# A change to a kernel

A Trainium2 kernel in raw Bass. Each change is traced through the code before it is run; then its result is given, and at the end why.

## The inputs

From the reference program:

~~~python
D_MODEL = 1024
BATCH = 1
SEQ = 512
DEPTH = 1
DEC_BATCH = 8
DEC_SEQ = 1
PAST_LEN = 256
PAGE_SIZE = 128
N_META = 16
MIX_WIDTH = D_MODEL
H_M = 4
D_V_M = MIX_WIDTH // 2 // H_M
D_QK_M = D_V_M // 2
H_DA = 4
D_V_DA = MIX_WIDTH // 2 // H_DA
D_QK_DA = D_V_DA // 2
CHUNK = 128
Q_BLOCK = 128
N_GROUPS = 4
EXPERTS_PER_GROUP = 8
N_EXPERTS = N_GROUPS * EXPERTS_PER_GROUP
TOP_K_IN_GROUP = 2
D_EXPERT = D_MODEL // 4
EPS = 1e-6
FORGET_BIAS = 3.0
PROJ_SIZES = (H_M * D_QK_M, H_M * D_QK_M, H_M * D_V_M, H_M * D_V_M, H_M, H_M,
              H_DA * 2 * D_QK_DA, H_DA * 2 * D_QK_DA, H_DA * D_V_DA)
PROJ_WIDTH = sum(PROJ_SIZES)
kernel_name = 'hymba_mlstm_diffattn_hmoe_step'
~~~

The reference program's inputs, by name, type and shape:

~~~text
x_prompt: float32 [1, 512, 1024]
x_sample: float32 [8, 1, 1024]
cache_k: float32 [1, 20, 128, 4, 128]
cache_v: float32 [1, 20, 128, 4, 128]
state_C: float32 [1, 8, 4, 128, 64]
state_n: float32 [1, 8, 4, 64]
state_m: float32 [1, 8, 4]
page_table: int32 [8, 2]
meta_tokens: float32 [16, 1024]
norm_mix: float32 [1, 1024]
w_in: float32 [1, 1024, 3080]
b_gates: float32 [1, 8]
head_norm_m: float32 [1, 128]
lambda_q1: float32 [1, 64]
lambda_k1: float32 [1, 64]
lambda_q2: float32 [1, 64]
lambda_k2: float32 [1, 64]
head_norm_da: float32 [1, 128]
w_out: float32 [1, 1024, 1024]
norm_ffn: float32 [1, 1024]
w_group: float32 [1, 1024, 4]
b_group: float32 [1, 4]
w_router: float32 [1, 1024, 32]
b_router: float32 [1, 32]
w_gate_e: float32 [1, 32, 1024, 256]
w_up_e: float32 [1, 32, 1024, 256]
w_down_e: float32 [1, 32, 256, 1024]
norm_final: float32 [1024]
~~~

## The kernel

This version passes the check below. Parts that the changes do not touch are left out, as marked.

~~~python
import math
from contextlib import ExitStack
import concourse.bass as bass
from concourse import mybir
D = 1024
SEQ = 512
NMETA = 16
NDEC = 8
PAST = 256
PAGE = 128
NPAGES = PAST // PAGE
NPOOL = 20
H = 4
DQ = 64
DV = 128
# ... lines 16 to 19 left out
KC = D // 128
# ... lines 21 to 53 left out
W_COLS = dict(mqk=0, mv=512, mo=1024, gates=1536, dq=1544, dk=2056, dv=2568)
BLOCKS = ["dv", "dq", "dk", "mqk", "mv", "mo", "wo0", "wo1"]
PROJ = BLOCKS[:6]
FEATURE = ("dq", "dk", "mqk")
UNITS = [(j, h) for j in (4, 0, 1, 2, 3) for h in range(H)]
def nrows(j):
    return 128 if j < NT else N4
# ... lines 61 to 67 stand in the diff
    def block(b):
        items = [("acc", b, m) for m in range(4)] + [("small", b)]
        if b != "dv" and b != "mo":
            items += [("ft", b)]
        if b == "dk":
# ... lines 73 to 77 left out
    order += block("dq") + [("gates",)]
    for m in range(4):
        order += [dk[m], ("decscore", 2 * m), ("decscore", 2 * m + 1)] + ([("rowexp",)] if m == 1 else [])
    mqk, mv, mo = block("mqk"), block("mv"), block("mo")
    halves = lambda items: [part for i in items for part in ([("pre",) + i[1:], i] if i[0] == "acc" else [i])]
# ... lines 83 to 86 left out
    order += dk[4:5] + a[:1] + dk[5:] + [("rows",)]
# ... lines 88 to 92 left out
    for u, work in zip(UNITS, beside):
        if prev:
            order.append(("tp",) + prev)
        order.append(("qk",) + u)
        if summed is not None:
            order.append(("ona", summed))
        order += work
        if normed is not None:
            order.append(("oa", normed))
        normed, summed = summed, None
        if prev:
            order.append(("pv",) + prev)
            whole += [prev[0]] if prev[1] == H - 1 else []
        if ("decsel",) in order and whole and u != UNITS[-1]:
            summed = whole.pop(0)
            order.append(("hsa", summed))
        prev = u
    order += [("oa", normed)] if normed is not None else []
    inner = tuple(i[1] for i in order if i[0] == "hsa")
# ... lines 112 to 117 left out
    order += [("decay", 0)] + more() + [("tp",) + prev, ("mqk_s", 0)] + more() + [("pv",) + prev] + norm("hsa")
    order += [("decay", 1), ("mpa", 0)] + gate() + more() + [("mqk_s", 1)] + norm("ona") + more() + [("mpb", 0), ("decay", 2)]
    order += norm("oa") + gate() + more() + [("mpa", 1)] + gate() + more() + [("mqk_s", 2)] + gate() + more()
    order += [("mpb", 1), ("decay", 3), ("mdec1",)] + more() + [("mpa", 2)] + gate() + more() + [("mqk_s", 3), ("wsk",)] + more()
    order += [("mpb", 2)] + gate() + more() + [("mpa", 3)] + more() + [("mpb", 3)] + more()
    order += [("hs", 0), ("hs", 1), ("on", 0)] + more() + [("hs", 2), ("on", 1), ("mdec2",), ("ot", 0)] + gate()
    for j in range(NTILES):
        order += [(k, j + d) for k, d in (("hs", 3), ("on", 2), ("ot", 1)) if j + d < NTILES]
        norm = [("rt", j - 1), ("xn", j - 1)] if j else []
        order += norm + [("wo", j, 0)] if j == T4 else [("wo", j, 0)] + norm
        order += [("wo", j, 1)] if j < T4 else []
        order += (gate() if j < 2 else []) + (gate() if j < 1 else [])
        order += [("logit", j - 1)] if j else []
        order += [("mdec3",)] if j == 2 else []
    assert not list(fill) and not list(sig)
    order += [("rt", T4), ("xn", T4), ("logit", T4), ("cfin", 0), ("rank",), ("cfin", 1), ("invert",), ("order",), ("weights",)]
    order += [("cfin", 2)]
# ... lines 135 to 140 left out
def banks_of(item):
    kind = item[0]
    if kind == "xt":
        return ("Sa",) if item[1] % 2 == 0 else ("Sb",)
    if kind == "acc":
        return ("a%d" % (item[2] % 2),)
    if kind in ("wo", "wa"):
        return ("a%d" % item[2],)
    if kind == "small":
        return (small_bank(item[1]),)
    if kind == "tp":
        return ("t", "m") if item[1] < NT else ("m",)
    if kind == "tok":
        return ("pt"[item[2] % 2],)
    if kind == "cfin":
        return ("Sa",) if item[1] == 2 else ()
    if kind == "rt":
        return ("Sb" if item[1] < T4 else "Sa",)
    return {"ot": ("Sa",), "gates": ("t", "p"), "ft": ("p",),
            "rct": ("t",), "decsm": ("t",), "dect": ("p",), "decmix": ("t",), "decmix2": ("p",), "decsel": ("t",), "qk": ("Sa", "Sb"), "pv": ("p",),
            "mqk_s": ("Sa", "Sb"), "mpa": ("t",), "mpb": ("p",), "oa": ("t",), "mdec2": ("t",),
            "logit": ("t",), "rank": ("p",), "invert": ("t",)}.get(kind, ())
def fillings():
    count, nth = {}, {}
    for item in ORDER:
# ... lines 166 to 181 left out
def build(nc, x_prompt, x_sample, cache_k, cache_v, state_C, state_n, state_m, page_table, meta_tokens,
# ... lines 183 to 189 left out
    with ctx:
        def sb(name, shape, dt=f32):
            return ctx.enter_context(nc.sbuf_tensor(name, shape, dt))
        def sem(name):
            return ctx.enter_context(nc.semaphore(name))
        def dram(name, shape):
            return nc.dram_tensor(name, shape, f32, kind="Internal").ap()
        tok_rows = dram("tok_rows", (TOK, D))
        x_rows = dram("x_rows", (TOK, D))
        out_rows, end_rows = dram("out_rows", (2 * SECOND, D)), dram("end_rows", (2 * SECOND, D))
# ... lines 200 to 205 left out
        XHT = sb("XHT", [128, 2 * NTILES * D + KC * TOK])
        X = XHT[:, 0:NTILES * D].rearrange("p (j d) -> p j d", d=D)
        HO = XHT[:, NTILES * D:2 * NTILES * D].rearrange("p (j d) -> p j d", d=D)
        hT = XHT[:, 2 * NTILES * D:].rearrange("p (k t) -> p k t", t=TOK)
# ... lines 210 to 212 left out
        MVA = sb("MVA", [128, NTILES, H, DV + 1])
        MO = sb("MO", [128, NTILES, H * DV])
        MK = sb("MK", [128, NTILES, H * DQ])
        ident, ones, tri = sb("ident", [128, 128]), sb("ones", [128, 128]), sb("tri", [128, 128])
        maskneg = sb("maskneg", [128, 128])
        gm, gda = sb("gm", [128, DV]), sb("gda", [128, DV])
        gmix, gffn = sb("gmix", [128, KC]), sb("gffn", [128, KC])
        wr = sb("wr", [128, KC, NGRP + NEXP])
        wg = sb("wg", [128, KC, 36])
# ... lines 222 to 226 left out
        ss, rr = sb("ss", [128, 16]), sb("rr", [128, 16])
        ss8, rr8 = sb("ss8", [128, NTILES, 8]), sb("rr8", [128, NTILES, 8])
        RC = sb("RC", [128, NTILES, 68])
# ... lines 230 to 251 left out
        Wd = sb("Wd", [128, NPAGES, 32])
        dcol = sb("dcol", [64, 8])
        padT = sb("padT", [128, H, N4])
        qk64 = sb("qk64", [64, 2, DQ])
        dr = sb("dr", [N4, 64])
        dqT = FT[:, 0:4 * TOK].rearrange("p (m t) -> p m t", t=TOK)
# ... lines 258 to 264 stand in the diff
        GB = SC[:, 0:H * TOK].rearrange("p (h t) -> p h t", t=TOK)
        WTs = [(SC[:, o:o + 1280], SC[0:NMETA, o + 1280:o + 1280 + TOK]) for o in (2208, 4040)]
        P2 = [SC[:, o:o + 2 * 528].rearrange("p (m s) -> p m s", m=2) for o in (2208, 4040)]
        AT = SC[:, 5096:5096 + 640].rearrange("p (b t) -> p b t", t=128)
        R = SC[:, 4040:4040 + TOK]
        junk = SC[:, 0:D]
        hoflat = HO[:, 3:5, :].rearrange("p a b -> p (a b)")
# ... lines 272 to 277 left out
        gfin = MK[:, :, :].rearrange("p a b -> p (a b)")[:, 0:D]
        kring = [MO[:, n, :] for n in range(5)]
        qring = [MVA[:, n, :, :].rearrange("p h d -> p (h d)")[:, 0:512] for n in range(NTILES)] + [kring[4]]
        vring = kring[:4] + [HO[:, n, 0:512] for n in range(4)]
# ... lines 282 to 284 left out
        sqd, junk2 = dvflat[:, 0:D], dvflat[:, D:2 * D]
        bank = [ctx.enter_context(nc.psum_tensor("bank%d" % n, [128, 512], f32)) for n in (0, 1)]
        Sps = ctx.enter_context(nc.psum_tensor("scores", [128, 2, 1024], f32))
        pt_, pp_ = (ctx.enter_context(nc.psum_tensor(n, [128, 512], f32)) for n in ("bank_t", "bank_p"))
        PS = {"a0": bank[0], "a1": bank[1], "t": pt_, "p": pp_, "m": Sps[:, 1, 896:1024]}
        filled = {b: sem("filled_" + b) for b in ("a0", "a1", "Sa", "Sb", "t", "p", "m")}
        freed = {b: sem("freed_" + b) for b in ("a0", "a1", "Sa", "Sb", "t", "p", "m")}
# ... lines 292 to 298 stand in the diff
        squares = sem("squares")
        rsq = sem("rsq")
        sums_ready = sem("sums_ready")
        hn_ready = sem("hn_ready")
        act_step, dve_step, pool_step = (sem(n) for n in ("act_step", "dve_step", "pool_step"))
# ... lines 304 to 353 left out
        Wdn = [e[:, 4096:6144].rearrange("p (f n) -> p f n", n=D) for e in eslot]
        XG = [DVt[:, 0:2, :].rearrange("p a b -> p (a b)"), DVt[:, 2:4, :].rearrange("p a b -> p (a b)")]
        mvflat = MVA[:, :, :, :].rearrange("p a b c -> p (a b c)")
        YO = [mvflat[:, 0:D], mvflat[:, D:2 * D]]
        hflat = XHT[:, 2 * NTILES * D:]
# ... lines 359 to 361 left out
        aT = [a.rearrange("p (f t) -> p f t", t=128)
              for a in (FT[:, 6144:6400], MK[:, :, :].rearrange("p a b -> p (a b)")[:, D:D + 256])]
# ... lines 364 to 415 left out
        YG = [WS[:, 3 * D * j:3 * D * j + 2 * D].rearrange("p (c d) -> p c d", c=2) for j in range(NT)]
        XE = [WS[:, 3 * D * j + 2 * D:3 * D * (j + 1)] for j in range(NT)] + [moflat[:, 2052:2116]]
# ... lines 418 to 424 left out
        def before(eng, item, b):
            if NTH[item, b]:
                eng.wait_ge(freed[b.rstrip("2")], NTH[item, b])
        def after(eng, item, b):
            eng.wait_ge(filled[b.rstrip("2")], NTH[item, b] + 1)
        def drained(eng, item, b):
            eng.wait_ge(freed[b.rstrip("2")], NTH[item, b] + 1)
        def late_bank(j, half):
            if j >= 2:
                return Sps[:, j - 2, 512 * half:512 * half + 512]
            return (bank, (pt_, pp_))[j][half][:, :]
        def spread(rows, first):
            return rows[first:first + NDEC].rearrange("b (s d) -> (b s) d", d=64)
        def reuse(eng, done, turns):
            if not (isinstance(turns, int) and turns == 0):
                eng.wait_ge(done, turns)
        def count(kind, *rest):
            n = 0
            for item in ORDER:
                if item[0] == kind:
                    n += 1
                    if item[1:] == rest:
# ... lines 447 to 459 left out
        UIDX = {u: n for n, u in enumerate(UNITS)}
        block = ctx.enter_context(nc.Block())
        @block.sync
        def _(sp):
            small = [(gffn[:, :], norm_ffn[0].rearrange("(p k) -> p k", k=KC)),
                     (bgi[:, :], b_gates[0, 0:H].rearrange("(h a) -> h a", a=1)),
                     (bgf[:, :], b_gates[0, H:2 * H].rearrange("(h a) -> h a", a=1)),
                     (wr[:, :, 0:NGRP], w_group[0].rearrange("(p k) n -> p k n", k=KC)),
                     (wr[:, :, NGRP:], w_router[0].rearrange("(p k) n -> p k n", k=KC)),
# ... lines 469 to 476 left out
            def load_x(j):
                sp.dma_start(X[:, j, :], x_prompt[0, 128 * j:128 * (j + 1), :]).then_inc(x_in[j], 16)
            def load_block(n):
                b = BLOCKS[n]
                if n >= 3:
                    sp.wait_ge(block_used, n - 2)
# ... lines 483 to 489 stand in the diff
                sp.dma_start(Wgu[w][:, 1], w_up_e[0, e].rearrange("(p k) n -> p k n", k=KC)).then_inc(up_in[w // 2], 16)
            def down(w, e):
                sp.dma_start(Wdn[w], w_down_e[0, e].rearrange("(p f) n -> p f n", f=FC)).then_inc(dn_in[w // 2], 16)
            for j in range(2):
                load_x(j)
            load_block(0)
            for j in range(2, NT):
                load_x(j)
            sp.wait_ge(pad_zeroed, 1)
# ... lines 499 to 505 stand in the diff
            load_block(2)
            for item in ORDER:
                kind = item[0]
                if kind == "small" and PROJ.index(item[1]) + 3 < len(BLOCKS):
                    load_block(PROJ.index(item[1]) + 3)
                if kind == "small":
# ... lines 512 to 527 left out
                    elif item[1] == "dv":
# ... lines 529 to 590 left out
                elif last_half(item):
# ... lines 592 to 595 left out
                    sp.dma_start(x_rows[128 * j:128 * j + nrows(j)], X[0:nrows(j), j, :]).then_inc(x_out, 16)
                    if j == 2:
                        drained(sp, ("rt", 1), "Sb")
                        gate(4, 4)
                    elif j == T4:
                        drained(sp, ("rt", 3), "Sb")
                        up(4, 4)
                elif kind == "xn":
# ... lines 604 to 607 left out
                    sp.dma_start(tok_rows[128 * j:128 * j + nrows(j)], HO[0:nrows(j), j, :]).then_inc(xrow_out, 16)
# ... lines 609 to 663 left out
            def further_pair(i):
                ids = [sp.value_load(TE[0:1, bass.DynSlice(2 * i + u, 1)], min_val=0, max_val=NEXP - 1) for u in range(2)]
                second = more - (2 * i + 1)
                def both(load, signal):
# ... lines 668 to 670 left out
                    with sp.If(second < 1):
                        sp.nop().then_inc(signal[0], 16)
# ... lines 673 to 705 left out
        def _(pool):
            steps = [0]
            def link(ins):
                steps[0] += 1
                ins.then_inc(pool_step, 1)
# ... lines 711 to 721 stand in the diff
                for m, o in ((mask1, 0), (mask2, 16)):
                    link(pool.memset(m[:, :], 0.0))
                    for g in range(4):
                        link(pool.affine_select(out=m[:, :], in_=m[:, :], compare_op=ALU.not_equal, fill=1.0,
                                                base=-(36 * g + o), pattern=[[-1, H]], channel_multiplier=1))
# ... lines 727 to 731 left out
                pool.nop().then_inc(sel_made, 1)
            def rsqrt(dst, src, width, wait_sem, wait_val):
                pool.wait_ge(wait_sem, wait_val)
                link(pool.tensor_scalar(dst, src, 1.0 / width, EPS, ALU.mult, ALU.add))
# ... lines 736 to 739 left out
            for j in range(NTILES):
                n = nrows(j)
                rsqrt(rr[0:n, j:j + 1], ss[0:n, j:j + 1], D, squares, j + 1)
# ... lines 743 to 767 left out
            pool.nop().then_inc(const_made, 1)
# ... lines 769 to 789 left out
            for item in ORDER:
                kind = item[0]
                if kind == "decay":
# ... lines 793 to 802 left out
                    if h == H - 1:
                        pool.wait_ge(mixed, len(UNITS))
                        link(pool.memset(maskneg[:, :], 0.0))
                        pool.nop().then_inc(sel_made, 1)
# ... lines 807 to 834 left out
            def few_masks():
# ... lines 836 to 842 left out
                pool.nop().then_inc(sel_made, 1)
# ... lines 844 to 854 left out
                pool.nop().then_inc(sel_made, 1)
# ... lines 856 to 892 left out
            pool.nop().then_inc(all_out, 1)
            for k, j in enumerate(LASTLY):
                rsqrt(rr[:, 10 + j:11 + j], ss[:, (15 if j == T4 else 10 + j):][:, 0:1], D, fsq, k + 1 + (k >= LASTLY.index(T4)))
        @block.scalar
        def _(act):
            steps = [0]
            def link(ins):
                steps[0] += 1
# ... lines 901 to 907 stand in the diff
                act.wait_ge(x_in[j], 16 if j < NT else 32)
                if j:
                    act.wait_ge(squares, j)
                act.activation(junk[0:n, :], X[0:n, j, :], ACT.Square, accum_out=ss[0:n, j:j + 1]).then_inc(squares, 1)
            def copy(dst, src, scale=1.0):
                return act.activation(dst, src, ACT.Copy, scale=scale)
            for item in ORDER:
                kind = item[0]
                if kind == "gates":
# ... lines 917 to 929 left out
                    link(act.activation(rE[:, :], rE[:, :], ACT.Exp, scale=-1.0))
                    act.activation(rE[:, :], rE[:, :], ACT.Ln, bias=1.0).then_inc(rows_ln, 1)
                elif kind == "acc":
                    b, m = item[1:]
                    if (b, m) == ("dq", 1):
                        g = w_in[0].rearrange("(p k) n -> p k n", k=KC)[:, :, W_COLS["gates"]:W_COLS["gates"] + 8]
                        act.wait_ge(wg_zeroed, 1)
# ... lines 937 to 939 left out
                    src = PS["a%d" % (m % 2)]
                    if b in FEATURE:
                        scale = DQ ** -0.5 if b == "dq" or (b == "mqk" and m >= 2) else 1.0
                        ins = copy(feat[b][:, m, 0:512], src[:, :], scale)
                    elif b == "dv":
                        ins = copy(DVt[:, m, :], src[:, :])
                    elif b == "mv":
                        if m == 0:
                            act.wait_ge(page_used, len(DEC))
                        ins = copy(MVA[:, m, :, 0:DV], src[:, :].rearrange("p (h d) -> p h d", d=DV))
                    else:
                        if m == 0:
                            after(act, ("decsel",), "t")
                        ins = act.activation(MO[:, m, :], src[:, :], ACT.Exp, scale=-1.0)
                    ins.then_inc(freed["a%d" % (m % 2)], 1)
                elif kind == "small":
# ... lines 956 to 958 left out
                    for u in range(2):
                        src = PS[r][64 * u:64 * u + N4, 0:256]
                        cols = slice(256 * u, 256 * u + 256)
                        if b == "dq":
                            ins = copy(tokst[0][0:N4, cols], src, DQ ** -0.5)
                        elif b == "dk":
                            ins = copy(tokst[1][0:N4, cols], src)
                        elif b == "mqk":
                            ins = copy(MK[0:N4, T4, :], src, DQ ** -0.5) if u else copy(MQ4, src)
                        elif b == "dv":
                            ins = copy(DVt[0:N4, T4, cols], src)
                        elif b == "mv":
                            ins = copy(MVA[0:N4, T4, 2 * u:2 * u + 2, 0:DV], src.rearrange("p (h d) -> p h d", d=DV))
                        else:
                            ins = act.activation(MO[0:N4, T4, cols], src, ACT.Exp, scale=-1.0)
                    ins.then_inc(freed[r], 1)
                elif kind == "ft":
                    b = item[1]
                    after(act, item, "p")
                    src = PS["p"][:, 0:4 * N4].rearrange("p (m t) -> p m t", t=N4)
                    copy(vT4[:, :, :] if b == "mv" else feat[b][:, :, 512:TOK], src).then_inc(freed["p"], 1)
# ... lines 980 to 988 left out
                elif kind == "rowexp":
# ... lines 990 to 992 left out
                    act.activation(R[64:64 + H, :], rM[:, :], ACT.Exp, scale=-1.0).then_inc(rows_exp, 1)
# ... lines 994 to 1003 left out
                elif kind == "qk":
# ... lines 1005 to 1012 left out
                    act.activation(P[0:n, 1, 0:w], Sps[0:n, 1, 0:w], ACT.Exp, bias=sums[0:n, 1:2],
                                   accum_out=sums[0:n, 3:4]).then_inc(freed["Sb"], 1)
# ... lines 1015 to 1023 left out
                elif kind == "pv":
# ... lines 1025 to 1032 left out
                    act.activation(HO[0:n, j, 512 + DV * h:512 + DV * (h + 1)], PS["p"][0:n, 0:DV], ACT.Copy,
                                   scale=rsum[0:n, UIDX[j, h]:UIDX[j, h] + 1]).then_inc(freed["p"], 1)
                elif kind == "decay":
# ... lines 1036 to 1041 left out
                    for i in range(NT):
                        act.activation(WT[:, OFF[i]:OFF[i] + 512 - 128 * i], GB[:, h, N4 + 128 * i:TOK], ACT.Exp,
                                       scale=-1.0, bias=RC[:, i, h:h + 1])
# ... lines 1045 to 1047 left out
                elif kind == "mdec1":
                    act.wait_ge(dm_ready, 1)
                    act.activation(dr[S0:N4, 8:16], dr[S0:N4, 16:24], ACT.Exp).then_inc(dm_exp, 1)
                    act.activation(dr[S0:N4, 24:28], dr[S0:N4, 4:8], ACT.Exp, scale=-1.0).then_inc(dm_exp, 1)
                elif item == ("cfin", 2):
                    after(act, item, "Sa")
                    copy(cfin, Sps[:, 0, 0:H * DQ].rearrange("p (h d) -> p h d", d=DQ))
                    copy(nfin, Sps[0:1, 0, 256:512]).then_inc(freed["Sa"], 1)
# ... lines 1056 to 1103 left out
            def first_half(i):
# ... lines 1105 to 1108 left out
                copy(YO[s][:, 0:512], Sps[:, 0, 0:512]).then_inc(y0, 1)
                if i == STATIC - 1:
                    copy(YO[s][:, 512:1024], Sps[:, 0, 512:1024]).then_inc(y1, 1)
            act.wait_ge(table_ready, 1)
            for i in range(STATIC):
# ... lines 1114 to 1121 left out
                copy(aT[s], Sps[:, 1, 512:768].rearrange("p (f t) -> p f t", t=128)).then_inc(at_evac, 1)
            first_half(STATIC - 1)
            def further_pair(i):
# ... lines 1125 to 1127 left out
                copy(aT[0], Sps[:, 1, 512:768].rearrange("p (f t) -> p f t", t=128)).then_inc(at_evac, 1)
                act.wait_ge(dn_filled, i + STATIC)
                copy(Yfar[:, 0:512], Sps[:, 0, 0:512]).then_inc(y0, 1)
# ... lines 1131 to 1140 left out
        def _(dve):
# ... lines 1142 to 1147 left out
            v.memset(X[0:N4, T4, :], 0.0).then_inc(pad_zeroed, 1)
            v.memset(wg[:, :, :], 0.0).then_inc(wg_zeroed, 1)
            link(v.memset(R[:, :], 0.0))
            link(v.memset(padT[:, :, :], 0.0))
            def transposed(item, src_banks, g, j):
                n = nrows(j)
                for half in range(2):
                    b, src = src_banks[half]
# ... lines 1156 to 1172 left out
            def decode_state(kind, item):
                r8 = slice(S0, N4)
                ig, lf = RC[r8, T4, 0:4], RC[r8, T4, 32:36]
                if kind == "mdec1":
# ... lines 1177 to 1182 left out
                    v.nop().then_inc(dw_made, 1)
# ... lines 1184 to 1204 left out
                    v.tensor_reduce(cq[:, :], QB, AX.X, ALU.add).then_inc(qb_used, 1)
                    dve.wait_ge(qb_used, 1)
                    v.tensor_copy(padT[:, :, S0:N4], cq[:, :].rearrange("p (b h) -> p h b", h=H)).then_inc(pad_ready, 1)
                elif kind == "mdec2":
                    after(dve, item, "t")
                    for h in range(H):
                        link(v.tensor_scalar(HO[r8, T4, DV * h:DV * (h + 1)], PS["t"][r8, DV * h:DV * (h + 1)],
                                             dr[r8, 56 + h:57 + h], None, ALU.mult))
                    v.nop().then_inc(freed["t"], 1)
                    for h in range(H):
                        link(v.scalar_tensor_tensor(HO[r8, T4, DV * h:DV * (h + 1)], MVA[r8, T4, h, 0:DV], dr[r8, 52 + h:53 + h],
                                                    HO[r8, T4, DV * h:DV * (h + 1)], ALU.mult, ALU.add))
# ... lines 1217 to 1227 left out
                elif kind == "wsk":
# ... lines 1229 to 1234 left out
                    v.nop().then_inc(wsk_ready, 1)
                else:
                    j, half = item[1:]
                    n = nrows(j)
# ... lines 1239 to 1271 left out
            for item in ORDER:
                kind = item[0]
                if kind == "xt":
                    j = item[1]
                    n = nrows(j)
# ... lines 1277 to 1283 stand in the diff
                    if j == T4:
                        dve.wait_ge(const_made, 1)
                        dve.wait_ge(ptab_in, 16)
                        link(v.tensor_copy(pfl[:, :], pidx[:, :]))
                        link(v.tensor_scalar(pback[:, :], pfl[:, :], -128.0, None, ALU.add))
                        v.tensor_scalar(pages[:, :], pages[:, :], float(PAGE), pfl[:, :], ALU.mult, ALU.add).then_inc(pages_ready, 1)
# ... lines 1290 to 1293 left out
                elif kind == "gates":
                    link(v.memset(HO[0:S0, T4, :], 0.0))
# ... lines 1296 to 1298 left out
                    v.tensor_reduce(lam[:, 0:2], lamv[:, 0:2, :], AX.X, ALU.add).then_inc(lam_sum, 1)
# ... lines 1300 to 1324 left out
                elif kind == "decscore":
# ... lines 1326 to 1328 left out
                    for p in range(NPAGES):
# ... lines 1330 to 1332 left out
                        v.tensor_reduce(Sd[:, p, 8 * b:8 * b + 8], kring[n % 4].rearrange("p (u d) -> p u d", d=DQ),
                                        AX.X, ALU.add).then_inc(page_used, 1)
# ... lines 1335 to 1337 left out
                elif kind == "decsm":
                    dve.wait_ge(qk64_in, 32)
                    link(v.tensor_tensor(qk64[:, 0, :], qk64[:, 0, :], qk64[:, 1, :], ALU.mult))
                    link(v.tensor_reduce(Sq[:, PAST:PAST + 1], qk64[:, 0, :], AX.X, ALU.add))
# ... lines 1342 to 1344 left out
                    v.tensor_reduce(dcol[:, 1:2], Sq[:, 0:PAST + 1], AX.X, ALU.max, negate=True).then_inc(dec_max, 1)
# ... lines 1346 to 1349 left out
                elif kind == "dect":
                    after(dve, item, "p")
                    v.tensor_reduce(Wd[:, :, :], PS["p"][:, 0:128].rearrange("p (a r m) -> p a r m", a=NPAGES, m=2),
                                    AX.X, ALU.add).then_inc(freed["p"], 1)
# ... lines 1354 to 1357 left out
                elif kind == "decsel":
                    dve.wait_ge(decps_in, 16)
                    link(v.tensor_reduce(dr[S0:N4, 48:52], dr[S0:N4, 40:48].rearrange("p (h m) -> p h m", m=2), AX.X, ALU.add))
                    drained(dve, ("small", "dv"), "t")
# ... lines 1362 to 1368 left out
                elif kind == "qk":
# ... lines 1370 to 1379 left out
                    v.tensor_reduce(sums[0:n, 0:2], Sps[0:n, :, 0:w], AX.X, ALU.max, negate=True).then_inc(maxed, 1)
                    drained(dve, item, "Sa")
                    drained(dve, item, "Sb")
# ... lines 1383 to 1387 left out
                elif kind == "mqk_s":
# ... lines 1389 to 1392 left out
                    v.tensor_tensor(WT[:, 0:896], WT[:, 0:896], Sps[:, 0, 0:896], ALU.mult).then_inc(freed["Sa"], 1)
# ... lines 1394 to 1396 left out
                    v.tensor_tensor(WTm[:, N4:TOK], WTm[:, N4:TOK], Sps[0:NMETA, 1, 512:1024], ALU.mult).then_inc(freed["Sb"], 1)
                elif kind in ("mpa", "mpb"):
# ... lines 1399 to 1403 left out
                    for jj, n in (((0, 3), 128),) if kind == "mpa" else (((3, 4), 128), ((4, 5), NMETA)):
                        o = 129 * (jj[0] - (0 if kind == "mpa" else 3))
                        k = jj[1] - jj[0]
                        src = PS[b][0:n, o:o + 129 * k].rearrange("p (j d) -> p j d", d=129)
# ... lines 1408 to 1445 left out
                elif kind == "xn":
# ... lines 1447 to 1449 left out
                    v.tensor_scalar(HO[0:n, j, :], X[0:n, j, :], rr[0:n, 5 + j:6 + j], None, ALU.mult).then_inc(xn_ready, 1)
# ... lines 1451 to 1468 left out
                elif kind == "rank":
# ... lines 1470 to 1484 left out
                    ein, o1, o2, tmp, rest = E8
# ... lines 1486 to 1510 left out
                    v.nop().then_inc(freed["p"], 1)
                elif kind == "invert":
# ... lines 1513 to 1515 left out
                    rows_found(slice(0, EARLY)).then_inc(ids_ready, 1)
                    dve.wait_ge(ids_ready, 1)
                    v.nop().then_inc(freed["t"], 1)
                elif kind == "order":
                    cnt = R192[:, 160:192]
                    one32, extra, key, key2, top, incl, below, rest, xin, xs, pos, d1, d2, q, u_ = e32
# ... lines 1522 to 1556 left out
                    v.nop().then_inc(table_ready, 1)
            def pair_places():
                one32, extra, key, key2, top, incl, below, rest, xin, xs, pos, d1, d2, q, u_ = e32
# ... lines 1560 to 1587 left out
            def late_rows():
# ... lines 1589 to 1596 left out
                rows_found(slice(EARLY, NPAIRS)).then_inc(ids_ready, 1)
# ... lines 1598 to 1609 left out
            def second_half(i):
# ... lines 1611 to 1614 left out
                v.tensor_copy(YO[s][:, 512:1024], Sps[:, 0, 512:1024]).then_inc(y1, 1)
# ... lines 1616 to 1659 left out
            def finish(k):
# ... lines 1661 to 1664 left out
                for c in ((slice(0, 64),) if j == T4 else (slice(0, 512), slice(512, D))):
                    v.scalar_tensor_tensor(XE[j][:, c], XE[j][:, c], rr[:, 10 + j:11 + j], gfew if j == T4 else gfin[:, c],
# ... lines 1667 to 1671 left out
            for i in range(STATIC):
# ... lines 1673 to 1679 left out
                if i == STATIC - 1:
                    dve.wait_ge(few_filled, 1)
                    v.tensor_copy(pwfew, Sps[:, 1, 0:2])
# ... lines 1683 to 1688 left out
            def further_pair(i):
# ... lines 1690 to 1694 left out
                v.tensor_copy(Yfar[:, 512:1024], Sps[:, 0, 512:1024]).then_inc(y1, 1)
# ... lines 1696 to 1710 left out
        def _(pe):
            def transpose_rows(rows, item, j):
                n = nrows(j)
                names = banks_of(item)
                for half in range(2):
                    b = names[min(half, len(names) - 1)]
                    if half == 0 or len(names) == 2:
                        before(pe, item, b)
                    dst = bank[half][:, :] if len(names) == 2 else Sps[:, b == "Sb", 512 * half:512 * half + 512]
                    for k in range(4):
# ... lines 1721 to 1726 stand in the diff
                    mm = pe.matmul(PS["t"][:, 0:2 * pairs], in_onehot[:, n, :],
                                   pair_onehot[:, n].rearrange("p o a -> p (o a)"), start=(n == 0), stop=(n == 9))
                return mm
            def mix_values(dst, rows):
                before(pe, item, dst)
                for b in rows:
# ... lines 1733 to 1739 left out
                    else:
                        mm.then_inc(filled[dst], 1)
                        after(pe, item, dst)
                        pe.nop().then_inc(vpage_used, 2)
            for item in ORDER:
# ... lines 1745 to 1754 stand in the diff
                    before(pe, item, "p")
                    for k in range(KC):
                        for u in range(2):
                            mm = pe.matmul(PS["t"][64 * u:64 * u + 36, 0:256], wg[:, k, :], hT[:, k, 256 * u:256 * u + 256],
                                           start=(k == 0), stop=(k == KC - 1))
                    mm.then_inc(filled["t"], 1)
                    for k in range(KC):
                        mm = pe.matmul(PS["p"][0:36, 0:N4], wg[:, k, :], hT[:, k, 512:TOK], start=(k == 0), stop=(k == KC - 1))
                    mm.then_inc(filled["p"], 1)
                elif kind in ("acc", "pre"):
                    b, m = item[1:]
                    kind = "post" if kind == "acc" and ("pre", b, m) in ORDER else kind
                    ks = dict(acc=range(KC), pre=range(KC // 2), post=range(KC // 2, KC))[kind]
# ... lines 1768 to 1774 stand in the diff
                    if b == "dv":
                        drained(pe, ("xt", m), banks_of(("xt", m))[0])
                    for k in ks:
                        if b in FEATURE:
                            mm = pe.matmul(PS[r][:, :], w[:, k, 128 * m:128 * (m + 1)], hT[:, k, 0:512],
                                           start=(k == 0), stop=(k == KC - 1))
                        else:
                            mm = pe.matmul(PS[r][:, :], hT[:, k, 128 * m:128 * (m + 1)], w[:, k, :],
                                           start=(k == 0), stop=(k == KC - 1))
                    if kind != "pre":
                        mm.then_inc(filled[r], 1)
                elif kind == "small":
                    b = item[1]
                    w = blkslot[BLOCKS.index(b) % 3]
                    if b == "dv":
                        drained(pe, ("xt", T4), banks_of(("xt", T4))[0])
                    r = small_bank(b)
                    before(pe, item, r)
                    for k in range(KC):
                        for u in range(2):
                            mm = pe.matmul(PS[r][64 * u:64 * u + N4, 0:256], hT[:, k, 512:TOK],
                                           w[:, k, 256 * u:256 * u + 256], start=(k == 0), stop=(k == KC - 1))
                    mm.then_inc(filled[r], 1)
                    after(pe, item, r)
                    pe.nop().then_inc(block_used, 1)
                elif kind == "ft":
                    b = item[1]
                    drained(pe, ("small", b), "t")
                    before(pe, item, "p")
                    for m in range(4):
                        cols = slice(128 * m, 128 * m + 128)
                        src = (MVA[0:N4, T4, m, 0:DV] if b == "mv" else tokst[0][0:N4, cols] if b == "dq" else
                               tokst[1][0:N4, cols] if b == "dk" else MQ4[:, cols] if m < 2 else
                               MK[0:N4, T4, 128 * (m - 2):128 * (m - 1)])
                        mm = pe.transpose(PS["p"][:, N4 * m:N4 * (m + 1)], src, ident[0:N4, 0:N4])
                    mm.then_inc(filled["p"], 1)
                elif kind == "tok":
# ... lines 1812 to 1817 left out
                    before(pe, item, r)
                    for m in range(m0, 4):
                        mm = pe.transpose(PS[r][:, 128 * (m - m0):128 * (m - m0 + 1)], feat[b][:, m, col(j):col(j) + 128],
                                          ident[:, :])
                    mm.then_inc(filled[r], 1)
                elif kind == "rct":
                    pe.wait_ge(rows_exp, 1)
                    pe.wait_ge(rows_scan, 3)
                    before(pe, item, "t")
                    for j in range(NTILES):
                        n = nrows(j)
                        c0 = N4 + 128 * j if j < NT else 0
                        mm = pe.transpose(PS["t"][0:n, 68 * j:68 * (j + 1)], R[0:68, c0:c0 + n], ident[0:68, 0:68])
                    mm.then_inc(filled["t"], 1)
                elif kind == "decsm":
                    pe.wait_ge(page_used, len(DEC))
                    before(pe, item, "t")
                    for p in range(NPAGES):
                        mm = pe.transpose(PS["t"][0:64, 128 * p:128 * (p + 1)], Sd[:, p, :], ident[:, :])
                    mm.then_inc(filled["t"], 1)
                elif kind == "dect":
                    pe.wait_ge(dec_coef, 1)
                    before(pe, item, "p")
                    for p in range(NPAGES):
                        mm = pe.transpose(PS["p"][:, 64 * p:64 * (p + 1)], Sq[:, 128 * p:128 * (p + 1)], ident[0:64, 0:64])
                    mm.then_inc(filled["p"], 1)
# ... lines 1844 to 1848 left out
                elif kind == "decsel":
# ... lines 1850 to 1854 left out
                    mm.then_inc(filled["t"], 1)
                elif kind == "qk":
# ... lines 1857 to 1863 left out
                    for m in range(2):
# ... lines 1865 to 1874 left out
                        mm.then_inc(filled[("Sa", "Sb")[m]], 1)
                elif kind == "tp":
# ... lines 1877 to 1882 left out
                    pe.transpose(PS["m"][0:NMETA, 0:n], P[0:n, 0, at_:at_ + NMETA], ident[0:n, 0:n]).then_inc(filled["m"], 1)
                    if j < NT:
# ... lines 1885 to 1887 left out
                        mm.then_inc(filled["t"], 1)
                elif kind == "pv":
# ... lines 1890 to 1894 left out
                    if UIDX[j, h] == 0:
                        drained(pe, ("acc", "dv", 3), "a1")
                        drained(pe, ("small", "dv"), "t")
# ... lines 1898 to 1903 left out
                    mm.then_inc(filled["p"], 1)
                elif kind == "mqk_s":
# ... lines 1906 to 1914 left out
                    for i, (half, o) in enumerate(places):
                        if i == 2:
                            mm.then_inc(filled["Sa"], 1)
                            before(pe, item, "Sb")
                        mm = pe.matmul(Sps[:, half, o:o + 512 - 128 * i], kT[:, 128 * i:128 * (i + 1)], qT[:, 128 * i:512],
                                       start=True, stop=True)
                    pe.matmul(Sps[0:NMETA, 1, 384:384 + NMETA], kT[:, 512:512 + NMETA], qT[:, 512:512 + NMETA],
                              start=True, stop=True)
                    pe.matmul(Sps[0:NMETA, 1, 512:1024], kT[:, 512:512 + NMETA], qT[:, 0:512], start=True, stop=True)\
                      .then_inc(filled["Sb"], 1)
                elif kind in ("mpa", "mpb"):
                    h = item[1]
                    WT, WTm = WTs[h % 2]
                    for b in ("Sa", "Sb"):
# ... lines 1929 to 1933 left out
                    before(pe, item, b)
# ... lines 1935 to 1943 left out
                    mm.then_inc(filled[b], 1)
                elif kind == "oa":
                    j = item[1]
                    n = nrows(j)
                    pe.wait_ge(ho_ready, NORMED["ona", j])
                    before(pe, item, "t")
                    for k in range(4):
                        mm = pe.transpose(PS["t"][:, 128 * k:128 * k + n], HO[0:n, j, 512 + 128 * k:640 + 128 * k], ident[0:n, 0:n])
                    mm.then_inc(filled["t"], 1)
                elif kind == "mdec2":
                    pe.wait_ge(pad_ready, 1)
                    before(pe, item, "t")
                    for h in range(H):
                        mm = pe.transpose(PS["t"][0:N4, DV * h:DV * (h + 1)], padT[:, h, :], ident[:, :])
                    mm.then_inc(filled["t"], 1)
                elif kind == "cfin":
                    part = item[1]
                    if part == 0:
                        pe.wait_ge(wsk_ready, 1)
                        before(pe, ("cfin", 2), "Sa")
                    for h in range(2 * part, 2 * part + 2) if part < 2 else ():
                        for j in range(NTILES):
                            n = 128 if j < NT else NMETA
                            pe.matmul(Sps[:, 0, DQ * h:DQ * (h + 1)], MVA[0:n, j, h, 0:DV], MK[0:n, j, DQ * h:DQ * (h + 1)],
                                      start=(j == 0), stop=(j == T4))
                    if part == 2:
                        for j in range(NTILES):
                            n = 128 if j < NT else NMETA
                            mm = pe.matmul(Sps[0:1, 0, 256:512], ones[0:n, 0:1], MK[0:n, j, :], start=(j == 0), stop=(j == T4))
                        mm.then_inc(filled["Sa"], 1)
                elif kind == "ot":
                    j = item[1]
                    n = nrows(j)
                    pe.wait_ge(ho_ready, NORMED["on", j])
                    before(pe, item, "Sa")
                    for k in range(4):
                        mm = pe.transpose(Sps[:, 0, 128 * k:128 * k + n], HO[0:n, j, 128 * k:128 * k + 128], ident[0:n, 0:n])
                    mm.then_inc(filled["Sa"], 1)
                elif kind in ("wa", "wo"):
                    j, half = item[1:]
                    n = nrows(j)
                    if kind == "wa":
                        rows, first = dqT, 4
                        drained(pe, ("oa", j), "t")
                        for bidx in (6, 7):
                            pe.wait_ge(block_in[bidx % 3], 16 * (bidx // 3 + 1))
                    else:
                        rows, first = hT, 0
                        drained(pe, ("ot", j), "Sa")
                    b = "a%d" % half
                    before(pe, item, b)
                    for k in range(4):
                        if j < T4:
                            mm = pe.matmul(PS[b][0:n, :], rows[:, k, col(j):col(j) + n], blkslot[(6 + half) % 3][:, first + k, :],
                                           start=(k == 0), stop=(k == 3))
                            continue
                        for u in range(2):
                            mm = pe.matmul(PS[b][64 * u:64 * u + n, :], rows[:, k, 512:TOK], blkslot[(6 + u) % 3][:, first + k, :],
                                           start=(k == 0), stop=(k == 3))
                    mm.then_inc(filled[b], 1)
                    if item == ("wo", T4, 0):
                        after(pe, item, b)
                        pe.nop().then_inc(block_used, 2)
                elif kind == "rt":
# ... lines 2008 to 2010 left out
                    transpose_rows(X[:, j, :], item, j)
                elif kind == "logit":
                    j = item[1]
                    n = nrows(j)
                    pe.wait_ge(const_in, 16 * NCONST)
                    drained(pe, ("rt", j), banks_of(("rt", j))[0])
                    before(pe, item, "t")
                    for k in range(KC):
                        mm = pe.matmul(PS["t"][0:n, 0:36], hT[:, k, col(j):col(j) + n], wr[:, k, :],
                                       start=(k == 0), stop=(k == KC - 1))
                    mm.then_inc(filled["t"], 1)
                elif kind == "rank":
                    pe.wait_ge(m_ready, 1)
                    before(pe, item, "p")
# ... lines 2025 to 2029 left out
                    mm.then_inc(filled["p"], 1)
                elif kind == "invert":
                    pe.wait_ge(onehots_ready, 1)
                    before(pe, item, "t")
                    find_rows(first_onehots, EARLY).then_inc(filled["t"], 1)
            def rows_out(src):
                for k in range(KC):
                    mm = pe.transpose(bank[k // 4][:, 128 * (k % 4):128 * (k % 4) + 128], src[:, k:D:KC], ident[:, :])
                return mm
            def gate_up(gu, rows, w, due, evacuated):
                for g, (loaded, done) in enumerate(((gate_in, gate_filled), (up_in, gu_filled))):
                    pe.wait_ge(loaded[w // 2], due)
                    for k in range(KC):
                        if g == 0 and k % 4 == 0:
                            pe.wait_ge(xt_evac, evacuated + (1 if k else 0))
                        for u in range(2):
                            mm = pe.matmul(gu[64 * u:64 * u + 64, DE * g:DE * g + DE], rows[:, k, 64 * u:64 * u + 64],
                                           Wgu[w + u][:, g, k, :], start=(k == 0), stop=(k == KC - 1))
                    mm.then_inc(done, 1)
            def turned(src):
                for f in range(FC):
                    mm = pe.transpose(Sps[:, 1, 512 + 128 * f:640 + 128 * f], src[:, f:DE:FC], ident[:, :])
                return mm
            def down(act_t, w):
                for half in range(2):
                    for f in range(FC):
                        for u in range(2):
                            mm = pe.matmul(Sps[64 * u:64 * u + 64, 0, 512 * half:512 * half + 512],
# ... lines 2058 to 2061 left out
            def xt(i):
# ... lines 2063 to 2078 left out
            for i in range(STATIC):
# ... lines 2080 to 2086 left out
                if i == STATIC - 1:
                    pe.wait_ge(sel_made, 2)
                    pe.matmul(Sps[:, 1, 0:2], pick, pw[0:N4, :, T4], start=True, stop=True).then_inc(few_filled, 1)
# ... lines 2090 to 2156 left out
~~~

## The check

Each version is built for the chip and then run in the instruction-level simulator with its race detector on. The run must end, and the outputs must be finite and agree with the reference within bounds. A version can fail by a data race, a semaphore race, a deadlock, NaN or inf, wrong values, a read of memory that it has not written, or a refusal by the build. The simulator fills memory that was never written with NaN and refuses most reads of bytes that still belong to an earlier tile.

## Change 1, to the kernel above

~~~diff
--- before.py
+++ after.py
@@ -61,7 +61,7 @@
 def col(j):
     return 128 * j
 def schedule():
-    order = [("xt", 0), ("xt", 1)]
+    order = [("xt", 0), ("xt", 1), ("pre", "dv", 0), ("pre", "dv", 1)]
     for m in range(NT):
         order += [("acc", "dv", m)] + ([("xt", m + 2)] if m + 2 < NTILES else [])
     order += [("small", "dv")]
@@ -258,7 +258,7 @@
         dkT = FT[:, 4 * TOK:8 * TOK].rearrange("p (m t) -> p m t", t=TOK)
         mqkT = FT[:, 8 * TOK:12 * TOK].rearrange("p (m t) -> p m t", t=TOK)
         feat = {"dq": dqT, "dk": dkT, "mqk": mqkT}
-        hn = [HO[:, 0, :], HO[:, 1, :]]
+        scale = [HO[:, n, 0:128] for n in range(2)]
         tokst = [HO[:, n // 2, 512 * (n % 2):512 * (n % 2) + 512] for n in range(6)]
         blkslot = [WS[:, 4096 * s:4096 * (s + 1)].rearrange("p (k n) -> p k n", n=512) for s in range(3)]
         SC = WS[:, 12288:18432]
@@ -292,7 +292,7 @@
         x_in = [sem("x_in%d" % j) for j in range(NTILES)]
         wg_in = sem("wg_in")
         const_in, const_made, pad_zeroed = sem("const_in"), sem("const_made"), sem("pad_zeroed")
-        gmix_in, ident_made, dr_zeroed, wg_zeroed = sem("gmix_in"), sem("ident_made"), sem("dr_zeroed"), sem("wg_zeroed")
+        gmix_in, dr_ident_made, head_in, wg_zeroed = sem("gmix_in"), sem("dr_ident_made"), sem("block_head_in"), sem("wg_zeroed")
         gfin_in = sem("gfin_in")
         block_in = [sem("block_in%d" % s) for s in range(3)]
         block_used = sem("block_used")
@@ -483,7 +483,10 @@
                 src = (w_out[0].rearrange("(k p) n -> p k n", k=KC)[:, :, 512 * int(b[2]):512 * int(b[2]) + 512]
                        if b[:2] == "wo" else
                        w_in[0].rearrange("(p k) n -> p k n", k=KC)[:, :, W_COLS[b]:W_COLS[b] + 512])
-                sp.dma_start(blkslot[n % 3], src).then_inc(block_in[n % 3], 16)
+                if n == 0:
+                    sp.dma_start(blkslot[0][:, 0:4], src[:, 0:4]).then_inc(head_in, 16)
+                rest = slice(4 if n == 0 else 0, KC)
+                sp.dma_start(blkslot[n % 3][:, rest], src[:, rest]).then_inc(block_in[n % 3], 16)
             def gate(w, e):
                 sp.dma_start(Wgu[w][:, 0], w_gate_e[0, e].rearrange("(p k) n -> p k n", k=KC)).then_inc(gate_in[w // 2], 16)
             def up(w, e):
@@ -499,7 +502,7 @@
             sp.dma_start(X[0:NMETA, T4, :], meta_tokens).then_inc(x_in[T4], 16)
             sp.dma_start(X[S0:N4, T4, :], x_sample[:, 0, :]).then_inc(x_in[T4], 16)
             load_block(1)
-            sp.wait_ge(dr_zeroed, 1)
+            sp.wait_ge(dr_ident_made, 1)
             assert len(small) == NCONST
             for dst, src in small:
                 sp.dma_start(dst, src, allow_slow_non_contiguous=True).then_inc(const_in, 16)
@@ -711,11 +714,11 @@
                 pool.wait_ge(pool_step, steps[0])
             pool.dma_start(pages[:, :], page_table.rearrange("b p -> (b p)").partition_broadcast(128)).then_inc(ptab_in, 16)
             link(pool.memset(dr[:, :], 0.0))
-            pool.nop().then_inc(dr_zeroed, 1)
+            pool.nop().then_inc(dr_ident_made, 1)
             link(pool.memset(ident[:, :], 0.0))
             link(pool.affine_select(out=ident[:, :], in_=ident[:, :], compare_op=ALU.not_equal, fill=1.0,
                                     base=0, pattern=[[-1, 128]], channel_multiplier=1))
-            pool.nop().then_inc(ident_made, 1)
+            pool.nop().then_inc(dr_ident_made, 1)
             link(pool.memset(neghalf[:, :], -0.5))
             roots = [0]
             def decode_masks():
@@ -901,7 +904,7 @@
                 ins.then_inc(act_step, 1)
                 act.wait_ge(act_step, steps[0])
             act.dma_start(gmix[:, :], norm_mix[0].rearrange("(p k) -> p k", k=KC)).then_inc(gmix_in, 16)
-            act.wait_ge(ident_made, 1)
+            act.wait_ge(dr_ident_made, 2)
             link(act.activation(lam[:, 5:6], ident[:, 0:1], ACT.Square))
             for j in range(NTILES):
                 n = nrows(j)
@@ -1277,7 +1280,10 @@
                     for i in ((0, 1) if j == 0 else (j + 1,) if j + 1 < NTILES else ()):
                         n = nrows(i)
                         dve.wait_ge(rsq, i + 1)
-                        v.tensor_scalar(hn[i % 2][0:n], X[0:n, i, :], rr[0:n, i:i + 1], None, ALU.mult).then_inc(hn_ready, 1)
+                        if i == 0:
+                            dve.wait_ge(dr_ident_made, 2)
+                        v.tensor_scalar(scale[i % 2][0:n, 0:n], ident[0:n, 0:n], rr[0:n, i:i + 1], None, ALU.mult)\
+                            .then_inc(hn_ready, 1)
                     if j == 0:
                         dve.wait_ge(gmix_in, 16)
                     transposed(item, tbanks(item), gmix, j)
@@ -1721,6 +1727,14 @@
                         mm = pe.transpose(dst[:, 128 * k:128 * k + n], rows[0:n, 4 * half + k:D:KC], ident[0:n, 0:n])
                     if len(names) == 2 or half == 1:
                         mm.then_inc(filled[b], 1)
+            def scaled_columns(item, j):
+                n = nrows(j)
+                b = banks_of(item)[0]
+                before(pe, item, b)
+                for k in range(KC):
+                    mm = pe.matmul(Sps[:, b == "Sb", 128 * k:128 * k + n], X[0:n, j, k:D:KC], scale[j % 2][0:n, 0:n],
+                                   start=True, stop=True)
+                mm.then_inc(filled[b], 1)
             def find_rows(buffers, pairs):
                 in_onehot, _, pair_onehot = buffers
                 for n in range(10):
@@ -1745,10 +1759,8 @@
                 kind = item[0]
                 if kind == "xt":
                     j = item[1]
-                    if j == 0:
-                        pe.wait_ge(ident_made, 1)
                     pe.wait_ge(hn_ready, j + 1)
-                    transpose_rows(hn[j % 2], item, j)
+                    scaled_columns(item, j)
                 elif kind == "gates":
                     pe.wait_ge(wg_in, 32)
                     before(pe, item, "t")
@@ -1768,7 +1780,9 @@
                     r = "a%d" % (m % 2)
                     n = BLOCKS.index(b)
                     w = blkslot[n % 3]
-                    if m == 0 and kind != "post":
+                    if m == 0 and b == "dv":
+                        pe.wait_ge(*((head_in, 16) if kind == "pre" else (block_in[0], 16)))
+                    elif m == 0 and kind != "post":
                         pe.wait_ge(block_in[n % 3], 16 * (n // 3 + 1))
                     if kind != "post":
                         before(pe, ("acc", b, m), r)
~~~

### Trace

1. The diff, in order.
 - `schedule`: adds `("pre","dv",0)` and `("pre","dv",1)` after `("xt",1)`. Touches banks a0, a1.
 - `hn` (two 1024-wide rows of HO) becomes `scale = HO[:, n, 0:128]`, n = 0, 1.
 - Semaphores: `dr_zeroed` and `ident_made` merge into `dr_ident_made`; `head_in` is new.
 - `load_block`: block 0 is split into k 0..3 (`head_in`) and k 4..7 (`block_in[0]`).
 - SP waits `dr_ident_made` 1; Pool increments it twice; ScalarE waits 2.
 - VectorE writes `ident * rr` into `scale`, not `X * rr` into `hn`.
 - TensorE: new `scaled_columns`, eight matmuls of X by `scale` into Sa/Sb; its ident wait goes.
 - `acc`/`pre` wait: a special case for dv at m == 0.

2. Order. The list begins xt0, xt1, pre0, pre1, acc0, xt2, acc1, xt3, acc2, xt4, acc3, small dv. `banks_of` gives `()` for kind `pre`, so filling numbers of a0 and a1 still come from the acc items: acc0 is a0 fill 0, acc1 is a1 fill 0, acc2 is a0 fill 1. Of kinds `pre` and `acc`, ScalarE evacuates only on `acc`. Filling numbers do not shift.

3. Could a bank be overwritten between the halves? pre0 has `ks = range(4)`, `start=(k == 0)` true at k=0, `stop` never, no increment. pre1 does the same in a1, another bank. acc0 becomes `post` through `("pre", b, m) in ORDER`: ks 4..7, start false, stop at 7, `filled["a0"]` to 1. Between them in a0 nothing is issued; xt2 writes Sps. The Trainium skill's PSUM page says a starting matmul clears the written bits of its own bank and quadrants only, so a1's start and the xt starts leave a0's bits set. a0 adds up all eight k.

4. Do pre0 and pre1 read ready operands? hT columns: `drained(pe, ("xt", m), banks_of(("xt", m))[0])`, which is Sa ≥ 1 for m=0 and Sb ≥ 1 for m=1; the same drains as the old acc items, taken earlier. Weights: pre0 takes `head_in` 16, covering k 0..3. pre1 has m=1 and takes no weight wait, but the queue already passed `head_in`, and it reads the same four. acc0 takes `(block_in[0], 16)` before k 4..7; acc1, acc2, acc3 and small dv follow it in program order. The m==0 test reaches `acc` too because the `dv` branch does not exclude `post`, which is precisely what is needed here.

5. Counts on `block_in[0]`. Block 0 gives 16 from its `rest` DMA (the head has its own semaphore). Block 3 (mqk) reuses slot 0 and waits 16*(3//3+1) = 32; block 6 waits 48. For n > 0 `rest` is slice(0, 8), the whole block. No two DMAs of block 0 share a semaphore, so the DMA page's warning on shared counts does not bite.

6. Merged semaphore: can an increment meet the wrong wait? Pool issues `link(memset dr)`, nop +1, memset ident, affine_select, nop +1. Each `link` waits for `pool_step`, so each nop fires after its data landed, even though a nop's increment by itself is no completion signal. Value 1 always means dr done; 2 always means both. Both come from one queue in order. SP needs only dr at 1; ScalarE and VectorE wait 2. There is no alternative source.

7. Layout of the new transpose. `matmul` gives lhsT.T @ rhs. lhsT = `X[0:n, j, k:D:KC]`, n partitions by 128 columns; rhs = diagonal n by n. Out[c, t] = X[t, 8c+k] * rr[t], at Sps plane column 128k + t. Old form: half h, inner k at 512h + 128k' from column 4h+k'; k=5 is h=1, k'=1, column 640 in both. Each output has at most 128 fp32 columns, inside one bank (k 0..3 first bank, 4..7 second). `before` once and `filled` once per item, on the last matmul, as with one name before. `transposed` still finds its values and counts. Multiplying by zeros and one scale in fp32 changes values negligibly.

8. A matmul sums over all n rows, so one unwritten or NaN row of X would spoil every column. Tiles 0..3 have 128 loaded rows. Tile 4: `v.memset(X[0:N4, T4, :], 0.0)` covers all N4 rows, then the meta and sample rows land. rr for pad rows comes from a zero square sum plus EPS, finite. `scale[j%2][0:n, 0:n]` is written over the same n by n that is read. Nothing unwritten enters.

9. TensorE now reads X, formerly read by VectorE. What orders the load? ScalarE waits `x_in[j]` (32 for tile 4), its Square increments `squares`; Pool's `rsqrt` waits `squares` j+1; VectorE waits `rsq` i+1; `hn_ready` j+1 releases TensorE. Every link follows from a wait, so the load precedes the read. X is overwritten only in the later output stages, past these banks' drains.

10. Reuse of `scale`. At xt0 VectorE writes i=0 and i=1 (`hn_ready` 1, 2) and evacuates Sa. At xt1 it writes i=2 into `scale[0]`, last read by TensorE's xt0; evacuating Sa required its `filled`, set by the eighth matmul, and the Trainium skill's TensorE page says matmuls complete in order. At xt3 i=4 replaces `scale[0]` after xt2 was evacuated. The last i is 4; at j=4 the loop is empty. WAR closes.

11. HO overlap: `scale[0]` lies in `tokst[0]`, `scale[1]` in `tokst[2]`. ScalarE writes `tokst[0]` at small dq after that item's fill, later in TensorE's queue than xt4. The new bytes are a subset of hn's, so other HO users meet a smaller footprint.

12. Removed ident wait on TensorE. VectorE waits `dr_ident_made` 2 before i=0, and `hn_ready` 1 carries that to TensorE before its first use of ident (ft dq). Ident's first reader on VectorE is covered by the same line.

13. Name capture: ScalarE's body assigns its own local `scale` but never uses the list. Printed VectorE and TensorE lines assign none; left-out lines cannot be judged.

14. Cycle check. TensorE at pre1 needs Sb drained; VectorE at xt1 needs `rsq` 3, which needs `x_in[2]`, issued by SP after block 0 without any wait. Pool and ScalarE do not wait on TensorE there. `head_in` is issued by SP without a wait also. No loop forms.

15. Weighing: no fault stands. The riskiest new access is TensorE's direct read of X beside the diagonal, closed by `pe.wait_ge(hn_ready, j + 1)` through rsq, squares and x_in; the split weight block closes on `(block_in[0], 16)` at acc0. The forecast is a pass, with the remaining doubt in unprinted uses of the renamed objects.

Verdict before the run: it passes the check (chance of passing: 90 in 100).

### Result

The version passed the check. It also gave the right result on a Trainium2 chip.

## Why change 1 passed

A near version failed with a semaphore race:

~~~text
SemaphoreRace: PE (I-3675) waits for semaphore $128 block_in0 >= 16, which can be met by SP (I-54) (incremented it to 16) and also by SP (I-55) (incremented it to 32): on hardware the wait may pass after either.
~~~

From that version to this one (the hunks that bear on the fault; 4 others are left out):

~~~diff
--- before.py
+++ after.py
@@ -293,5 +293,5 @@
         wg_in = sem("wg_in")
         const_in, const_made, pad_zeroed = sem("const_in"), sem("const_made"), sem("pad_zeroed")
-        gmix_in, ident_made, dr_zeroed, wg_zeroed = sem("gmix_in"), sem("ident_made"), sem("dr_zeroed"), sem("wg_zeroed")
+        gmix_in, dr_ident_made, head_in, wg_zeroed = sem("gmix_in"), sem("dr_ident_made"), sem("block_head_in"), sem("wg_zeroed")
         gfin_in = sem("gfin_in")
         block_in = [sem("block_in%d" % s) for s in range(3)]
@@ -436,6 +436,4 @@
         def spread(rows, first):
             return rows[first:first + NDEC].rearrange("b (s d) -> (b s) d", d=64)
-        def loaded(n):
-            return 16 * (n // 3 + 1) + (0 if n % 3 else 16)
         def reuse(eng, done, turns):
             if not (isinstance(turns, int) and turns == 0):
@@ -486,6 +484,8 @@
                        if b[:2] == "wo" else
                        w_in[0].rearrange("(p k) n -> p k n", k=KC)[:, :, W_COLS[b]:W_COLS[b] + 512])
-                for k in (slice(0, 4), slice(4, KC)) if n == 0 else (slice(0, KC),):
-                    sp.dma_start(blkslot[n % 3][:, k], src[:, k]).then_inc(block_in[n % 3], 16)
+                if n == 0:
+                    sp.dma_start(blkslot[0][:, 0:4], src[:, 0:4]).then_inc(head_in, 16)
+                rest = slice(4 if n == 0 else 0, KC)
+                sp.dma_start(blkslot[n % 3][:, rest], src[:, rest]).then_inc(block_in[n % 3], 16)
             def gate(w, e):
                 sp.dma_start(Wgu[w][:, 0], w_gate_e[0, e].rearrange("(p k) n -> p k n", k=KC)).then_inc(gate_in[w // 2], 16)
@@ -1782,7 +1782,7 @@
                     w = blkslot[n % 3]
                     if m == 0 and b == "dv":
-                        pe.wait_ge(block_in[0], {"pre": 16, "post": 32}[kind])
+                        pe.wait_ge(*((head_in, 16) if kind == "pre" else (block_in[0], 16)))
                     elif m == 0 and kind != "post":
-                        pe.wait_ge(block_in[n % 3], loaded(n))
+                        pe.wait_ge(block_in[n % 3], 16 * (n // 3 + 1))
                     if kind != "post":
                         before(pe, ("acc", b, m), r)
@@ -2001,5 +2001,5 @@
                         drained(pe, ("oa", j), "t")
                         for bidx in (6, 7):
-                            pe.wait_ge(block_in[bidx % 3], loaded(bidx))
+                            pe.wait_ge(block_in[bidx % 3], 16 * (bidx // 3 + 1))
                     else:
                         rows, first = hT, 0
~~~

The easiest place to break was the split load of block 0. TensorE's `("pre","dv",0)` needs only k 0..3, while SP issues the copy of k 4..7 right behind with no wait. Here the head copy ends in `.then_inc(head_in, 16)` and TensorE takes `(head_in, 16) if kind == "pre"`. Printed code shows one increment of `head_in`, so 16 has one meaning. The post half takes `(block_in[0], 16)`, which only the k 4..7 copy can meet: block 3, the next load on that semaphore, waits `sp.wait_ge(block_used, n - 2)`, and `block_used` rises after small dv.

The near version put both halves on `block_in[n % 3]` and waited 16 for the pre. The message names the pair: SP I-54 takes `block_in0` to 16, I-55 to 32, and PE I-3675 waits for 16. The wait for 16 does not count the second copy's increment, and nothing orders that increment after the wait or after the first copy's increment, so the two race. The DMA page gives the chip reason: each copy's engines finish separately, so two copies in flight on one semaphore can fill a count before the first has landed. Its `loaded(n)` correction only shifted the later counts.

The bank state holds too: the post half starts at k=4 with `start=(k == 0)` false, and nothing else fills a0 or a1 between.

The trace in hindsight. Steps 4 and 5 decided it: `head_in` 16 for k 0..3, `block_in[0]` 16 for k 4..7, then 32 for block 3 and 48 for block 6, all of which recount correctly. Step 5 also named the shared-count hazard that the near version met. Step 9's claim that X is overwritten only in later stages, and step 12's that TensorE first uses ident at ft dq, rest partly on left-out lines. So does step 13's doubt over other uses of the name `scale`. The pass settles these for the simulator; the separate chip result was right as well.

To carry over. When one DMA is split so that a consumer can start on the first part, check that the first part's wait is on a semaphore which the second part, already in flight, cannot raise, and recount every later wait on the old semaphore.
